# Earlier token gather for the next expert item, a single-engine evacuation of the expert output, and re-spaced vector work in the attention head loop

A Trainium2 kernel in raw Bass, reviewed for correctness before it was run.

## The reference

~~~python
import math
import jax, jax.numpy as jnp
from jax import lax
import numpy as np
D_MODEL = 1024
BATCH = 1
SEQ = 256
DEPTH = 2
ATTN_HEADS = 8
HEAD_DIM = 64
ATTN_WIDTH = ATTN_HEADS * HEAD_DIM
LRU_BLOCKS = 8
LRU_BLOCK_W = 64
LRU_WIDTH = LRU_BLOCKS * LRU_BLOCK_W
MIX_WIDTH = ATTN_WIDTH + LRU_WIDTH
IN_COLS = 3 * ATTN_WIDTH + 2 * LRU_WIDTH
DILATED_PAIRS = ((128, 1), (512, 4), (2048, 16))
Q_BLOCK = 128
ROT_DIM = HEAD_DIM // 4
ROPE_THETA = 500000.0
ATTN_SCALE = 1.0 / math.sqrt(HEAD_DIM)
NEG_INF = -1e30
CONV_W = 4
LRU_C = 8.0
D_FF = 3584
N_EXPERTS = 8
TOP_K = 2
N_DENSE = (DEPTH + 1) // 2
N_MOE = DEPTH // 2
RMS_EPS = 1e-6
kernel_name = "hymba_dilated_rglru_moe_trunk"
def rmsnorm(x, g):
    xf = x.astype(jnp.float32)
    var = jnp.mean(xf * xf, axis=-1, keepdims=True)
    return (xf * lax.rsqrt(var + RMS_EPS) * g.astype(jnp.float32)).astype(x.dtype)
def partial_rotary(t, positions):
    half = ROT_DIM // 2
    inv_freq = ROPE_THETA ** (-jnp.arange(half, dtype=jnp.float32) / half)
    ang = positions.astype(jnp.float32)[..., None] * inv_freq
    cos = jnp.cos(ang)[:, :, None, :]
    sin = jnp.sin(ang)[:, :, None, :]
    tf = t.astype(jnp.float32)
    t1 = tf[..., :half]
    t2 = tf[..., half:ROT_DIM]
    out = jnp.concatenate([t1 * cos - t2 * sin, t2 * cos + t1 * sin, tf[..., ROT_DIM:]], axis=-1)
    return out.astype(t.dtype)
def dilated_branch(q, k, v, window, dilation):
    B, S, H, Dh = q.shape
    L = S // dilation
    w_sub = window // dilation
    nb = -(-L // Q_BLOCK)
    Lp = nb * Q_BLOCK
    def to_sub(t):
        t = t.reshape(B, L, dilation, H, Dh).transpose(0, 2, 1, 3, 4)
        return jnp.pad(t, ((0, 0), (0, 0), (0, Lp - L), (0, 0), (0, 0)))
    qs, ks, vs = to_sub(q), to_sub(k), to_sub(v)
    blk = (B, dilation, nb, Q_BLOCK, H, Dh)
    qb = qs.reshape(blk)
    def band_keys(t):
        prev = jnp.pad(t, ((0, 0), (0, 0), (Q_BLOCK, 0), (0, 0), (0, 0)))[:, :, :Lp]
        return jnp.concatenate([prev.reshape(blk), t.reshape(blk)], axis=3)
    kb, vb = band_keys(ks), band_keys(vs)
    s = jnp.einsum('bgnqhd,bgnkhd->bgnhqk', qb, kb) * ATTN_SCALE
    qi = jnp.arange(Q_BLOCK)[:, None]
    kj = jnp.arange(2 * Q_BLOCK)[None, :]
    delta = Q_BLOCK + qi - kj
    band = (delta >= 0) & (delta <= w_sub)
    blk_id = jnp.arange(nb)[:, None, None]
    valid = band[None] & ((blk_id > 0) | (kj[None] >= Q_BLOCK))
    s = jnp.where(valid[None, None, :, None], s, NEG_INF)
    m = jnp.max(s, axis=-1, keepdims=True)
    p = jnp.exp(s - m)
    den = jnp.sum(p, axis=-1)
    o = jnp.einsum('bgnhqk,bgnkhd->bgnqhd', p, vb)
    o = o / jnp.swapaxes(den, -1, -2)[..., None]
    lse = jnp.swapaxes(m[..., 0] + jnp.log(den), -1, -2)
    o = o.reshape(B, dilation, Lp, H, Dh)[:, :, :L].transpose(0, 2, 1, 3, 4).reshape(B, S, H, Dh)
    lse = lse.reshape(B, dilation, Lp, H)[:, :, :L].transpose(0, 2, 1, 3).reshape(B, S, H)
    return o, lse
def dilated_mixture_attention(q, k, v):
    qf, kf, vf = q.astype(jnp.float32), k.astype(jnp.float32), v.astype(jnp.float32)
    outs, lses = [], []
    for window, dilation in DILATED_PAIRS:
        o, lse = dilated_branch(qf, kf, vf, window, dilation)
        outs.append(o)
        lses.append(lse)
    w = jax.nn.softmax(jnp.stack(lses, axis=0), axis=0)
    o = jnp.sum(w[..., None] * jnp.stack(outs, axis=0), axis=0)
    return o.astype(q.dtype)
def causal_dwconv(u, w, b):
    S = u.shape[1]
    up = jnp.pad(u, ((0, 0), (CONV_W - 1, 0), (0, 0)))
    y = b
    for tap in range(CONV_W):
        y = y + up[:, tap:tap + S] * w[tap]
    return y
def rg_lru(u, w_r, b_r, w_i, b_i, lam):
    B, S, _ = u.shape
    uf = u.astype(jnp.float32)
    ub = uf.reshape(B, S, LRU_BLOCKS, LRU_BLOCK_W)
    r = jax.nn.sigmoid(jnp.einsum('bsgi,gij->bsgj', ub, w_r.astype(jnp.float32)).reshape(B, S, -1)
                       + b_r.astype(jnp.float32))
    i = jax.nn.sigmoid(jnp.einsum('bsgi,gij->bsgj', ub, w_i.astype(jnp.float32)).reshape(B, S, -1)
                       + b_i.astype(jnp.float32))
    log_a = -LRU_C * r * jax.nn.softplus(-lam.astype(jnp.float32))
    a = jnp.exp(log_a)
    mult = jnp.sqrt(-jnp.expm1(2.0 * log_a))
    bterm = mult * i * uf
    def combine(left, right):
        a1, b1 = left
        a2, b2 = right
        return a1 * a2, a2 * b1 + b2
    _, h = lax.associative_scan(combine, (a, bterm), axis=1)
    return h.astype(u.dtype)
def swiglu(t, wg, wu, wd):
    return (jax.nn.silu(t @ wg) * (t @ wu)) @ wd
def moe_ffn(h, router_w, wg, wu, wd):
    B, S, D = h.shape
    t = h.reshape(-1, D)
    logits = t.astype(jnp.float32) @ router_w.astype(jnp.float32)
    vals, idx = lax.top_k(logits, TOP_K)
    probs = jax.nn.softmax(vals, axis=-1)
    gates = jnp.sum(jax.nn.one_hot(idx, N_EXPERTS, dtype=jnp.float32) * probs[..., None], axis=1)
    y = jnp.zeros(t.shape, jnp.float32)
    for e in range(N_EXPERTS):
        y = y + gates[:, e:e + 1] * swiglu(t, wg[e], wu[e], wd[e]).astype(jnp.float32)
    return y.astype(h.dtype).reshape(B, S, D)
def setup_inputs(seed: int = 0) -> dict:
    key = jax.random.key(seed)
    ks = jax.random.split(key, 26)
    f32 = jnp.float32
    def nrm(k, shape, fan_in):
        return jax.random.normal(k, shape, f32) * (fan_in ** -0.5)
    def gain(k, shape):
        return 1.0 + 0.02 * jax.random.normal(k, shape, f32)
    x = jax.random.normal(ks[0], (BATCH, SEQ, D_MODEL), f32)
    offset = jax.random.randint(ks[1], (BATCH, 1), 0, 4096, dtype=jnp.int32)
    positions = (offset + jnp.arange(SEQ, dtype=jnp.int32)[None, :]).astype(jnp.int32)
    u = jax.random.uniform(ks[2], (DEPTH, LRU_WIDTH), f32, 0.9, 0.999)
    a0 = u ** (1.0 / LRU_C)
    lru_lambda = jnp.log(a0) - jnp.log1p(-a0)
    return {
        "x": x,
        "positions": positions,
        "pre_mix_g": gain(ks[3], (DEPTH, D_MODEL)),
        "w_in": nrm(ks[4], (DEPTH, D_MODEL, IN_COLS), D_MODEL),
        "conv_w": nrm(ks[5], (DEPTH, CONV_W, LRU_WIDTH), CONV_W),
        "conv_b": 0.02 * jax.random.normal(ks[6], (DEPTH, LRU_WIDTH), f32),
        "w_rgate": nrm(ks[7], (DEPTH, LRU_BLOCKS, LRU_BLOCK_W, LRU_BLOCK_W), LRU_BLOCK_W),
        "b_rgate": 0.02 * jax.random.normal(ks[8], (DEPTH, LRU_WIDTH), f32),
        "w_igate": nrm(ks[9], (DEPTH, LRU_BLOCKS, LRU_BLOCK_W, LRU_BLOCK_W), LRU_BLOCK_W),
        "b_igate": 0.02 * jax.random.normal(ks[10], (DEPTH, LRU_WIDTH), f32),
        "lru_lambda": lru_lambda,
        "attn_out_g": gain(ks[11], (DEPTH, ATTN_WIDTH)),
        "lru_out_g": gain(ks[12], (DEPTH, LRU_WIDTH)),
        "w_out": nrm(ks[13], (DEPTH, MIX_WIDTH, D_MODEL), MIX_WIDTH),
        "post_mix_g": gain(ks[14], (DEPTH, D_MODEL)),
        "pre_ffn_g": gain(ks[15], (DEPTH, D_MODEL)),
        "post_ffn_g": gain(ks[16], (DEPTH, D_MODEL)),
        "dense_w_gate": nrm(ks[17], (N_DENSE, D_MODEL, D_FF), D_MODEL),
        "dense_w_up": nrm(ks[18], (N_DENSE, D_MODEL, D_FF), D_MODEL),
        "dense_w_down": nrm(ks[19], (N_DENSE, D_FF, D_MODEL), D_FF),
        "router_w": nrm(ks[20], (N_MOE, D_MODEL, N_EXPERTS), D_MODEL),
        "moe_w_gate": nrm(ks[21], (N_MOE, N_EXPERTS, D_MODEL, D_FF), D_MODEL),
        "moe_w_up": nrm(ks[22], (N_MOE, N_EXPERTS, D_MODEL, D_FF), D_MODEL),
        "moe_w_down": nrm(ks[23], (N_MOE, N_EXPERTS, D_FF, D_MODEL), D_FF),
    }
def reference(x, positions, pre_mix_g, w_in, conv_w, conv_b, w_rgate, b_rgate, w_igate, b_igate,
              lru_lambda, attn_out_g, lru_out_g, w_out, post_mix_g, pre_ffn_g, post_ffn_g,
              dense_w_gate, dense_w_up, dense_w_down, router_w, moe_w_gate, moe_w_up, moe_w_down):
    B, S, _ = x.shape
    c1 = ATTN_WIDTH
    c2 = 2 * ATTN_WIDTH
    c3 = 3 * ATTN_WIDTH
    c4 = 3 * ATTN_WIDTH + LRU_WIDTH
    for l in range(DEPTH):
        h = rmsnorm(x, pre_mix_g[l])
        z = h @ w_in[l]
        q = z[..., :c1].reshape(B, S, ATTN_HEADS, HEAD_DIM)
        k = z[..., c1:c2].reshape(B, S, ATTN_HEADS, HEAD_DIM)
        v = z[..., c2:c3].reshape(B, S, ATTN_HEADS, HEAD_DIM)
        u = z[..., c3:c4]
        g = z[..., c4:]
        q = partial_rotary(q, positions)
        k = partial_rotary(k, positions)
        attn = dilated_mixture_attention(q, k, v).reshape(B, S, ATTN_WIDTH)
        uc = causal_dwconv(u, conv_w[l], conv_b[l])
        rec = rg_lru(uc, w_rgate[l], b_rgate[l], w_igate[l], b_igate[l], lru_lambda[l])
        rec = jax.nn.gelu(g) * rec
        mixed = jnp.concatenate([rmsnorm(attn, attn_out_g[l]), rmsnorm(rec, lru_out_g[l])], axis=-1)
        x = x + rmsnorm(mixed @ w_out[l], post_mix_g[l])
        h = rmsnorm(x, pre_ffn_g[l])
        if l % 2 == 0:
            j = l // 2
            f = swiglu(h, dense_w_gate[j], dense_w_up[j], dense_w_down[j])
        else:
            j = l // 2
            f = moe_ffn(h, router_w[j], moe_w_gate[j], moe_w_up[j], moe_w_down[j])
        x = x + rmsnorm(f, post_ffn_g[l])
    return x
_drawn_inputs = setup_inputs
def setup_inputs(seed=0):
    import zlib
    import numpy as np
    out = dict(_drawn_inputs(seed))
    spreads = {}
    factors = {'b_rgate': 8.0, 'b_igate': 8.0}
    for name, (base, spread) in spreads.items():
        noise = np.random.default_rng([zlib.crc32(name.encode()), seed]).standard_normal(out[name].shape)
        drawn = base * np.exp(spread * noise) if base else spread * noise
        out[name] = __import__('jax').numpy.asarray(drawn.astype(out[name].dtype))
    for name, factor in factors.items():
        out[name] = (out[name] * factor).astype(out[name].dtype)
    return out
~~~

## The kernel before

This version passed the check below.

Parts that the change does not touch are left out, as marked.

~~~python
from contextlib import ExitStack
import math
import numpy as np
import concourse.bass as bass
from concourse import mybir
F32 = mybir.dt.float32
F32R = mybir.dt.float32r
I32 = mybir.dt.int32
ALU = mybir.AluOpType
ACT = mybir.ActivationFunctionType
AX_X = mybir.AxisListType.X
P = 128
T = 256
TT = T // P
D = 1024
DK = D // P
LAYERS = 2
HEADS, DH = 8, 64
AW = HEADS * DH
LW = 512
LJ = LW // P
ROT = DH // 4
HALF = ROT // 2
TAPS = 4
FF = 3584
EXPERTS = 8
EPS = 1e-6
NEG = -1e30
SCALE = 1.0 / math.sqrt(DH)
UCOLS = 2048
HCOLS = UCOLS // 2
RING = 7
AHEAD = 7
FC = UCOLS // DK
NCH = FF // FC
FPC = FC // P
EC = 512
ENC = FF // EC
ETC = EC // P
C = 128
NCHUNK = -(-T // C)
NCAND = (NCHUNK - 1) * EXPERTS
NEXTRA = (2 * T - 1) // C
NITEM = EXPERTS + NEXTRA
IN_ORDER = [6, 7, 8, 9, 0, 1, 2, 3, 4, 5]
OUT_ORDER = [2, 3, 0, 1]
# ... lines 47 to 58 left out
DENSE_UNITS = dense_units()
EXPERT_UNITS = expert_units()
NEU = len(EXPERT_UNITS)
PRE = []
# ... lines 63 to 67 left out
NPRE = len(PRE)
assert NEU % RING == 0 and (2 * NEU) % AHEAD == 0
PRE_AT = {u: n for n, u in enumerate(PRE)}
PARAM_COLS = [("conv_w", LAYERS * LJ * TAPS),
# ... lines 72 to 74 left out
CONST_COLS = [("ident", P), ("tri", P), ("iota", P), ("mask", T), ("inv_freq", HALF),
# ... lines 76 to 82 left out
PAR, NPAR = columns(PARAM_COLS)
CON, NCON = columns(CONST_COLS)
# ... lines 85 to 103 left out
PRE_MIX, ATTN, POST_MIX, PRE_FFN, POST_FFN = range(5)
def stat(layer, which, tt):
    return (layer * 5 + which) * TT + tt
def build(nc, x, positions, consts, params, gains, gate_blocks, in_units, out_units,
          dense_gate, dense_up, dense_down, moe_gate, moe_up, moe_down, out):
    with ExitStack() as ctx:
        def sb(name, shape, dt=F32):
            return ctx.enter_context(nc.sbuf_tensor(name, shape, dt))
        def sem(name):
            return ctx.enter_context(nc.semaphore(name))
# ... lines 114 to 180 left out
        psum = ctx.enter_context(nc.psum_tensor("psum", [P, 8, 512], F32))
        ps = [psum[:, i, :] for i in range(8)]
        NORM_BANKS = (0, 1, 6, 7)
        def cc(name, a=None, b=None):
            lo, hi = CON[name]
            return con[:, lo + (a or 0):(lo + b) if b is not None else hi]
        def pc(name, i):
            lo, _ = PAR[name]
            return par[:, lo + i:lo + i + 1]
# ... lines 190 to 256 left out
        top_diff = sem("top_diff")
        exp_diff = sem("exp_diff")
        mask_ready = sem("mask_ready")
        slots_mm = sem("slots_mm")
        routed = sem("routed")
        pick_ready = sem("pick_ready")
        pick_g_ready = sem("pick_g_ready")
        pick_tr = sem("pick_tr")
        pick_gT_ready = sem("pick_gT_ready")
        gathered = sem("gathered")
        tok_hi_ready = sem("tok_hi_ready")
        tok_ready = sem("tok_ready")
        ye_dve = sem("ye_dve")
        ye_act = sem("ye_act")
        comb_ready = sem("comb_ready")
        comb_added = sem("comb_added")
        dve_chain = sem("dve_chain")
        stored = sem("stored")
        block = ctx.enter_context(nc.Block())
        @block.sync
        def _(sync):
            sync.dma_start(xs[:, 0, :], x[0]).then_inc(x_loaded[0], 16)
            sync.dma_start(xs[:, 1, :], x[1]).then_inc(x_loaded[1], 16)
            sync.dma_start(gain[:, 0, :], gains[0:1].partition_broadcast(P)).then_inc(pre_gain_loaded, 16)
            sync.dma_start(con[:, :], consts).then_inc(consts_loaded, 16)
            sync.dma_start(par[:, :], params).then_inc(params_loaded, 16)
            source = {"gate": dense_gate, "up": dense_up, "down": dense_down}
            for n, (kind, layer, i) in enumerate(PRE):
                if n >= RING:
# ... lines 286 to 294 left out
            def item_loads(item, expert, units=EXPERT_UNITS):
                for n, (kind, c, i) in enumerate(units):
                    sync.wait_ge(lo_ready, item * (2 * NEU) + 2 * (NPRE + n - RING + 1))
                    sync.dma_start(ring[:, (NPRE + n) % RING, :],
                                   source_e[kind][expert, 2 * c + i]).then_inc(unit_loaded[(NPRE + n) % RING], 16)
            with sync.Fori(0, EXPERTS) as item:
                item_loads(item, item)
# ... lines 302 to 308 left out
            for tt in range(TT):
                sync.wait_ge(x_updated, TT * (2 * LAYERS - 1) + tt + 1)
                sync.dma_start(out[tt], xs[:, tt, :]).then_inc(stored, 16)
            sync.wait_ge(stored, 16 * TT)
# ... lines 313 to 329 left out
        def _(pe):
# ... lines 331 to 356 left out
            def channels(n, bank, layer=None):
                for s in range(2):
# ... lines 359 to 361 left out
                    for j in range(2):
                        w = cols(half_at(2 * n + s), j * P, P, FC)
                        for k in range(4):
                            mm = product(ps[bank + j][:, 0:T], w(k), hT(4 * s + k),
                                         start=(s == 0 and k == 0), stop=(s == 1 and k == 3))
                    mm.then_inc(half_done, 1)
            def tokens(n, bank, at, halves=(0, 1)):
                for s in halves:
                    pe.wait_ge(lo_ready, 2 * n + s + 1)
                    w = cols(half_at(2 * n + s), 0, FC, FC)
                    for tt in range(TT):
                        for k in range(4):
                            mm = product(ps[bank + tt][:, at * FC:(at + 1) * FC],
                                         hT(4 * s + k, tt * P, (tt + 1) * P), w(k),
                                         start=(s == 0 and k == 0), stop=(s == 1 and k == 3))
                    mm.then_inc(half_done, 1)
            def last_rows(n, stationary):
                pe.wait_ge(lo_ready, 2 * n + 2)
                for tt in range(TT):
                    for s in range(2):
# ... lines 382 to 384 left out
                        if tt == TT - 1:
                            mm.then_inc(half_done, 1)
                    if tt == 0:
                        mm.then_inc(tile0_done, 1)
            def mixer(layer):
# ... lines 390 to 425 left out
                pe.wait_ge(qkT_ready, 2 * (layer + 1))
                pe.wait_ge(rmsR_ready, layer + 1)
                def scores(h):
                    if h >= 2:
# ... lines 430 to 461 left out
                def project(n, s, k):
                    pe.wait_ge(lo_ready, 2 * n + s + 1)
                    for tt in range(TT):
                        for half in range(2):
                            w = cols(half_at(2 * n + s), half * 512, 512, D)(0)
                            mm = product(ps[2 + 2 * tt + half], hT(k, tt * P, (tt + 1) * P), w,
                                         start=(k == LJ), stop=False)
                    mm.then_inc(half_done, 1)
                pe.wait_ge(mixR_ready, layer + 1)
                for i in range(3):
# ... lines 472 to 485 left out
            def dense():
                norm_transposes(0, PRE_FFN)
                for n, (kind, c) in enumerate(DENSE_UNITS):
# ... lines 489 to 499 left out
                    for s in range(2):
# ... lines 501 to 511 left out
                        else:
                            at = T * (kind == "up")
                            for f in range(FPC):
                                w = cols(half_at(2 * n + s), f * P, P, FC)
                                for k in range(4):
                                    mm = product(ps[bank + f][:, at:at + T], w(k), hT(4 * s + k),
                                                 start=(s == 0 and k == 0), stop=(s == 1 and k == 3))
                        mm.then_inc(half_done, 1)
            mixer(0)
            dense()
# ... lines 522 to 539 left out
            pe.matmul(ps[4][:, 2 * EXPERTS:3 * EXPERTS], ones[:, :], mask_te[:, 1, :],
                      start=False, stop=True).then_inc(slots_mm, 1)
            def gather(b):
                for k in range(4):
                    for tt in range(TT):
# ... lines 545 to 547 left out
                mm.then_inc(gathered, 1)
            pe.wait_ge(pick_ready, 1)
            gather(0)
            gather(1)
            pe.wait_ge(routed, 1)
            extras = pe.value_load(extra_i[0:1, 0:1], min_val=0, max_val=NEXTRA)
            with pe.Fori(0, extras + EXPERTS) as item:
                def turn_prod(c):
                    pe.wait_ge(prod_ready, item * ENC + (NCH + c + 1))
                    for f in range(ETC):
                        mm = pe.transpose(ps[6][:, f * C:(f + 1) * C], prod[:, c % 2, f * P:(f + 1) * P], ident)
                    mm.then_inc(prod_tr, 1)
                for n, (kind, c, i) in enumerate(EXPERT_UNITS):
                    if (kind, c) == ("gate", 0):
                        pe.wait_ge(tok_ready, item * 2 + (i + 1))
                    if (kind, c, i) == ("gate", 1, 0):
                        pe.wait_ge(comb_added, item * 4 + 1)
                    if (kind, c, i) == ("up", c, 0) and c >= 1:
                        turn_prod(c - 1)
                    if (kind, c, i) == ("down", ENC - 2, 1):
                        turn_prod(ENC - 1)
                    if kind == "down" and i == 0:
                        pe.wait_ge(act_ready, item * ENC + (NCH + c + 1))
                    for s in range(2):
                        h = 2 * (NPRE + n) + s
                        pe.wait_ge(lo_ready, item * (2 * NEU) + (h + 1))
                        if kind == "down":
                            f = 2 * i + s
                            a = (act_hi[:, f, (c % 2) * P:(c % 2 + 1) * P], act_lo[:, f, (c % 2) * P:(c % 2 + 1) * P])
                            for half in range(2):
                                w = cols(half_at(h), half * 512, 512, D)(0)
                                mm = product(ps[4 + half], a, w, start=(c == 0 and f == 0),
                                             stop=(c == ENC - 1 and f == ETC - 1))
                        else:
                            w = cols(half_at(h), 0, EC, EC)
                            for k in range(2):
                                kk = 4 * i + 2 * s + k
                                mm = product(ps[2 * (c % 2) + (kind == "up")], hT(kk, 0, C), w(k),
                                             start=(kk == 0), stop=(kk == DK - 1))
                        mm.then_inc(half_done, 1)
                    if (kind, c, i) == ("down", 0, 1):
                        pe.wait_ge(pick_g_ready, item + 1)
                        for tt in range(TT):
                            mm = pe.transpose(ps[7][:, tt * P:(tt + 1) * P], pick_g[:, tt, :], ident)
                        mm.then_inc(pick_tr, 1)
                pe.wait_ge(pick_ready, item + 2)
                gather(0)
                pe.wait_ge(pick_gT_ready, item + 1)
                pe.wait_ge(ye_dve, item + 1)
                pe.wait_ge(ye_act, item + 1)
                for o, bank in enumerate((2, 3, 6, 7)):
                    tt, half = o // 2, o % 2
                    pe.matmul(ps[bank], pick_gT[:, tt * P:(tt + 1) * P],
                              ye[:, half * 512:(half + 1) * 512], start=True, stop=True).then_inc(comb_ready, 1)
                gather(1)
        @block.scalar
        def _(act):
            act.dma_start(pos_i[:, :], positions).then_inc(pos_loaded, 16)
            def load_layer(layer):
                if layer == 0:
                    act.wait_ge(cleared, 2)
                else:
                    act.wait_ge(gates_mm, LJ * layer)
                act.dma_start(gain[:, 1:3, :], gains[LAYERS * 2 + 2 * layer:LAYERS * 2 + 2 * layer + 2]
                              .partition_broadcast(P)).then_inc(gain_loaded, 16)
                for h in range(2):
                    act.dma_start(blocks[h * 64:(h + 1) * 64, :, :, h * 64:(h + 1) * 64],
# ... lines 615 to 619 left out
            def split_hi(h, item=None):
# ... lines 621 to 626 left out
                if h >= AHEAD:
                    act.wait_ge(half_done, done)
                act.activation(w_hi[:, h % AHEAD, :], ring[:, n % RING, (h % 2) * HCOLS:(h % 2 + 1) * HCOLS],
                               ACT.Copy).then_inc(hi_ready, 1)
            def keep_up(units, halves=AHEAD):
                while split_next[0] < 2 * units + halves:
# ... lines 633 to 649 left out
            def norm_hi(layer, which):
                n = 2 * layer + (which == PRE_FFN)
                for b, bank in enumerate(NORM_BANKS):
# ... lines 653 to 655 left out
                    act.activation(hT_hi[:, 2 * b:2 * b + 2, :], ps[bank].rearrange("p (a t) -> p a t", a=2),
                                   ACT.Copy).then_inc(hT_hi_ready, 1)
            def small_functions():
                act.wait_ge(params_loaded, 16)
                a, b = PAR["router_w"]
                act.activation(rw_hi[:, :, :], par[:, a:b].rearrange("p (k e) -> p k e", k=DK),
                               ACT.Copy).then_inc(rw_hi_ready, 1)
                act.wait_ge(angles_ready, 1)
                act.activation(cs[:, :, :, :], small[:, 2:4, :, :], ACT.Sin).then_inc(cs_ready, 1)
# ... lines 665 to 667 left out
            def mixer(layer):
# ... lines 669 to 675 left out
                for i in range(2):
                    act.wait_ge(half_done, 2 * (first + i + 1))
                    act.activation(u_pad[:, 2 * i:2 * i + 2, TAPS - 1:], psum[:, 2 * i:2 * i + 2, 0:T],
                                   ACT.Copy).then_inc(u_evac, 1)
                    keep_up(first + i + 1)
                for i in range(2):
                    act.wait_ge(half_done, 2 * (first + i + 3))
                    act.activation(lru_g[:, 2 * i:2 * i + 2, :], psum[:, 4 + 2 * i:6 + 2 * i, 0:T],
                                   ACT.Gelu_apprx_tanh).then_inc(gelu_ready, 1)
                    keep_up(first + i + 3)
                act.wait_ge(sp_ready, 1)
                for j in range(LJ):
# ... lines 688 to 690 left out
                    act.activation(lru_b[:, j, :], bank[:, T:2 * T], ACT.Sigmoid,
                                   bias=pc("b_igate", layer * LJ + j)).then_inc(sigmoids, 1)
                act.wait_ge(sigmoids, LJ * (layer + 1))
                for j in range(LJ):
# ... lines 695 to 704 left out
                act.wait_ge(rec_ready, layer + 1)
                act.activation(lru_d[:, :, :], lru_y[:, :, :], ACT.Square).then_inc(rec2_ready, 1)
                for i in range(7, 10):
                    keep_up(first + i)
                act.wait_ge(ssR_ready, layer + 1)
                act.activation(lru_b[:, 0, :], ps[0][:, 0:T], ACT.Sqrt, bias=eps[:, :],
                               scale=1.0 / LW).then_inc(rmsR_ready, 1)
                for i, (bank, hi) in enumerate(((4, q_hi), (6, k_hi))):
                    act.wait_ge(qk_tr, 4 * layer + 2 * (i + 1))
                    act.activation(hi[:, :, :],
                                   psum[:, bank:bank + 2, :].rearrange("p b (a t) -> p (b a) t", a=2),
                                   ACT.Copy).then_inc(qkT_hi_ready, 1)
                act.wait_ge(half_done, 2 * (first + 10))
                act.activation(v_at, psum[:, 2:4, :], ACT.Copy).then_inc(v_evac, 1)
                for h in range(HEADS):
                    if h == 2:
                        act.wait_ge(mixR_f32, layer + 1)
                        act.activation(hT_hi[:, LJ:DK, :], lru_y[:, :, :], ACT.Copy).then_inc(mixR_hi, 1)
                    act.wait_ge(masked_ready, HEADS * layer + h + 1)
                    for tt, c in enumerate((slice(0, P), slice(P, 3 * P))):
                        ins = act.activation(probs[:, h % 2, c], masked[:, h % 2, c], ACT.Exp, scale=SCALE,
                                             bias=negmax[:, h % 2, 2 + tt:3 + tt], accum_out=den[:, h, tt:tt + 1])
                    ins.then_inc(probs_ready, 1)
                for tt in range(TT):
                    act.wait_ge(o_ready, TT * layer + tt + 1)
                    sumsq(stat(layer, ATTN, tt), o_at[:, tt, :])
                keep_up(first + 10)
                keep_up(first + 11)
                for b in range(2):
                    act.wait_ge(o_tr, 2 * layer + b + 1)
                    for k in (2 * b, 2 * b + 1):
                        ins = act.activation(hT_hi[:, k, :], ps[b][:, (k % 2) * T:(k % 2 + 1) * T], ACT.Identity,
                                             scale=pc("attn_out_g", layer * LJ + k))
                    ins.then_inc(mixA_hi, 1)
                keep_up(first + 12)
                keep_up(first + 13)
                act.wait_ge(tile0_done, 2 * layer + 1)
                sumsq(stat(layer, POST_MIX, 0), tokens_of(0))
                act.wait_ge(half_done, 2 * (first + 14))
                sumsq(stat(layer, POST_MIX, 1), tokens_of(1))
                sumsq_x(layer, PRE_FFN)
# ... lines 746 to 751 left out
            for n, (kind, c) in enumerate(DENSE_UNITS):
                if kind == "up":
                    act.wait_ge(half_done, 2 * (n0 + n + 1))
                    bank = (0, 6)[c % 2]
                    act.activation(silu[:, c % 2, :].rearrange("p (f t) -> p f t", f=FPC), psum[:, bank:bank + 2, 0:T],
                                   ACT.Silu).then_inc(silu_ready, 1)
                if n + 1 < len(DENSE_UNITS):
                    keep_up(n0 + n + 1)
                if kind == "up":
                    act.wait_ge(prod_ready, c + 1)
                    act.activation(act_hi[:, FPC * (c % 2):FPC * (c % 2 + 1), :],
                                   prod[:, c % 2, :].rearrange("p (f t) -> p f t", f=FPC),
                                   ACT.Copy).then_inc(act_hi_ready, 1)
            act.wait_ge(tile0_done, 2)
            sumsq(stat(0, POST_FFN, 0), tokens_of(0))
            act.wait_ge(half_done, 2 * (n0 + len(DENSE_UNITS)))
            sumsq(stat(0, POST_FFN, 1), tokens_of(1))
            sumsq_x(1, PRE_MIX)
            mixer(1)
            act.wait_ge(top_diff, 1)
            act.activation(top[:, 3, :], top[:, 2, :], ACT.Exp).then_inc(exp_diff, 1)
            def tok_hi(first, banks=(0, 1)):
                for b in banks:
                    act.wait_ge(gathered, first + (b + 1))
                    act.activation(hT_hi[:, 4 * b:4 * b + 4, 0:C], ps[b].rearrange("p (k c) -> p k c", k=4),
                                   ACT.Copy).then_inc(tok_hi_ready, 1)
            tok_hi(0)
            act.wait_ge(routed, 1)
            extras = act.value_load(extra_i[0:1, 0:1], min_val=0, max_val=NEXTRA)
            with act.Fori(0, extras + EXPERTS) as item:
                def turned_hi(c):
                    act.wait_ge(prod_tr, item * ENC + (c + 1))
                    act.activation(act_hi[:, :, (c % 2) * P:(c % 2 + 1) * P], ps[6].rearrange("p (f c) -> p f c", f=ETC),
                                   ACT.Copy).then_inc(act_hi_ready, 1)
                for n, (kind, c, i) in enumerate(EXPERT_UNITS):
                    if kind == "up" and i == 1:
                        act.wait_ge(half_done, item * (2 * NEU) + 2 * (NPRE + n + 1))
                        act.activation(silu[:, c % 2, :], ps[2 * (c % 2)], ACT.Silu).then_inc(silu_ready, 1)
                    if kind == "gate" and i == 1 and c >= 1:
                        turned_hi(c - 1)
                    if (kind, c, i) == ("down", ENC - 2, 0):
                        turned_hi(ENC - 1)
                    if (kind, c, i) == ("down", 0, 1):
                        act.wait_ge(pick_tr, item + 1)
                        act.activation(pick_gT, ps[7][:, 0:T], ACT.Copy).then_inc(pick_gT_ready, 1)
                    if (kind, c, i) == ("down", ENC - 1, 1):
                        act.wait_ge(half_done, item * (2 * NEU) + 2 * (NPRE + NEU))
                        act.activation(ye[:, 512:D], ps[5], ACT.Copy).then_inc(ye_act, 1)
                    for s in range(2):
                        split_hi(2 * (NPRE + n) + s + AHEAD, item)
                tok_hi(item * 2 + 2)
            for tt in range(TT):
                act.wait_ge(comb_added, (extras + EXPERTS) * 4 + (2 * tt - 1))
                sumsq(stat(1, POST_FFN, tt), y_sum[:, tt, :])
        @block.vector
        def _(dve):
            links = [0]
            def link(ins):
                links[0] += 1
                ins.then_inc(dve_chain, 1)
                dve.wait_ge(dve_chain, links[0])
            split_next = [0]
            def split_lo(h, item=None):
                ready = h + 1 if item is None else item * (2 * NEU) + (h + 1)
                dve.wait_ge(hi_ready, ready)
                dve.tensor_tensor(w_lo[:, h % AHEAD, :],
# ... lines 818 to 919 left out
            def mixer(layer):
# ... lines 921 to 930 left out
                for j in range(LJ):
# ... lines 932 to 935 left out
                    for t in range(1, TAPS):
                        ins = dve.scalar_tensor_tensor(out=lru_y[:, j, :], in0=u_pad[:, j, t:t + T], scalar=w[t],
                                                       in1=lru_y[:, j, :], op0=ALU.mult, op1=ALU.add)
                        if t < TAPS - 1:
                            link(ins)
                    ins.then_inc(conv_ready, 1)
                    if j % 2 == 1:
                        keep_up(first + j // 2 + 1)
# ... lines 944 to 957 left out
                dve.wait_ge(gelu_ready, 2 * (layer + 1))
                dve.tensor_tensor(lru_y[:, :, :], lru_a[:, :, :], lru_g[:, :, :], ALU.mult).then_inc(rec_ready, 1)
                keep_up(first + 6)
                dve.wait_ge(half_done, 2 * (first + 6))
                dve.tensor_copy(qk[:, :, 0:AW], psum[:, 4:6, :]).then_inc(qk_evac, 1)
                keep_up(first + 7)
                keep_up(first + 8)
                dve.wait_ge(half_done, 2 * (first + 8))
                dve.tensor_copy(qk[:, :, AW:2 * AW], psum[:, 6:8, :]).then_inc(qk_evac, 1)
                dve.wait_ge(qk_evac, 2 * (layer + 1))
                dve.wait_ge(rec_ready, layer + 1)
                for tt in range(TT):
                    if layer == 0:
                        dve.wait_ge(cs_ready, 1)
                    rotate(layer, tt)
                keep_up(first + 9)
                for i, (bank, hi, lo) in enumerate(((4, q_hi, q_lo), (6, k_hi, k_lo))):
                    dve.wait_ge(qkT_hi_ready, 2 * layer + i + 1)
                    minus(lo[:, :, :], psum[:, bank:bank + 2, :].rearrange("p b (a t) -> p (b a) t", a=2),
                          hi[:, :, :]).then_inc(qkT_ready, 1)
                def lru_normalised():
                    dve.wait_ge(rmsR_ready, layer + 1)
                    link(dve.reciprocal(lru_b[:, 1, :], lru_b[:, 0, :]))
                    for j in range(LJ):
                        ins = dve.scalar_tensor_tensor(out=lru_y[:, j, :], in0=lru_y[:, j, :],
                                                       scalar=pc("lru_out_g", layer * LJ + j), in1=lru_b[:, 1, :],
                                                       op0=ALU.mult, op1=ALU.mult)
                    ins.then_inc(mixR_f32, 1)
                def mask_head(h):
                    dve.wait_ge(scores_ready, HEADS * layer + h + 1)
                    if h >= 2:
                        dve.wait_ge(probs_ready, HEADS * layer + h - 1)
                    dve.tensor_tensor_reduce(masked[:, h % 2, 0:P], ps[h % 2][:, 0:P], cc("mask", P, T), 1.0, 3 * NEG,
                                             ALU.add, ALU.max, negmax[:, h % 2, 0:1])
                    link(dve.tensor_tensor_reduce(masked[:, h % 2, P:3 * P], ps[h % 2][:, P:3 * P], cc("mask"), 1.0,
                                                  3 * NEG, ALU.add, ALU.max, negmax[:, h % 2, 1:2]))
                    dve.tensor_scalar(negmax[:, h % 2, 2:4], negmax[:, h % 2, 0:2], -SCALE, None,
                                      ALU.mult).then_inc(masked_ready, 1)
                def turned(h):
                    dve.wait_ge(probs_tr, HEADS * layer + h + 1)
                    if h >= 2:
                        dve.wait_ge(pv_done, HEADS * layer + h - 1)
                    dve.tensor_copy(probsT[:, h % 2, :], ps[4 + h % 2][:, 0:3 * P]).then_inc(probsT_ready, 1)
                for h in range(HEADS + 1):
                    if h < HEADS:
                        mask_head(h)
                    if h >= 1:
                        turned(h - 1)
                    if h == 1:
                        lru_normalised()
                    if h == 6 and layer == LAYERS - 1:
                        dve.memset(y_sum[:, :, :], 0.0).then_inc(comb_added, 1)
                    if h == 4:
                        dve.wait_ge(mixR_f32, layer + 1)
                        dve.wait_ge(mixR_hi, layer + 1)
                        minus(hT_lo[:, LJ:DK, :], lru_y[:, :, :], hT_hi[:, LJ:DK, :]).then_inc(mixR_ready, 1)
                dve.wait_ge(probs_ready, HEADS * (layer + 1))
                link(dve.reciprocal(rden[:, :, :], den[:, :, :]))
                dve.wait_ge(pv_done, HEADS * (layer + 1))
                for tt in range(TT):
                    dve.tensor_tensor(o_at[:, tt, :].rearrange("p (h d) -> p h d", d=DH),
                                      ps[6 + tt].rearrange("p (h d) -> p h d", d=DH),
                                      rden[:, :, tt:tt + 1].to_broadcast([P, HEADS, DH]),
                                      ALU.mult).then_inc(o_ready, 1)
                for tt in range(TT):
# ... lines 1023 to 1028 left out
                for b in range(2):
                    dve.wait_ge(mixA_hi, 2 * layer + b + 1)
                    for k in (2 * b, 2 * b + 1):
                        ins = dve.scalar_tensor_tensor(out=hT_lo[:, k, :], in0=ps[b][:, (k % 2) * T:(k % 2 + 1) * T],
                                                       scalar=pc("attn_out_g", layer * LJ + k),
                                                       in1=hT_hi[:, k, :].bitcast(F32),
                                                       op0=ALU.mult, op1=ALU.subtract)
                    ins.then_inc(mixA_ready, 1)
                keep_up(first + 12)
                keep_up(first + 13)
# ... lines 1039 to 1044 left out
            for n, (kind, c) in enumerate(DENSE_UNITS):
                if kind == "up":
                    bank = (0, 6)[c % 2]
                    dve.wait_ge(silu_ready, c + 1)
                    two = [v[:, c % 2, :].rearrange("p (f t) -> p f t", f=FPC) for v in (prod, silu)]
                    dve.tensor_tensor(two[0], two[1], psum[:, bank:bank + 2, T:2 * T], ALU.mult).then_inc(prod_ready, 1)
                if n + 1 < len(DENSE_UNITS):
                    keep_up(n0 + n + 1)
# ... lines 1053 to 1087 left out
            def one_hots(dst, item, gated, done):
                for tt in range(TT):
                    g = item_gate[:, tt, bass.ds(item, 1)] if gated else None
                    ins = dve.tensor_scalar(dst[:, tt, :], cc("iota", 0, C), item_slot[:, tt, bass.ds(item, 1)], g,
                                            ALU.is_equal, *([ALU.mult] if gated else []))
                ins.then_inc(done, 1)
            one_hots(pick, 0, False, pick_ready)
            def tok_lo(first, banks=(0, 1)):
                for b in banks:
                    dve.wait_ge(tok_hi_ready, first + (b + 1))
# ... lines 1098 to 1108 left out
            link(dve.tensor_tensor(is_cand[:, :, :], cand[:, 2, :].unsqueeze(1).to_broadcast(per_item),
                                   cc("nth").unsqueeze(2).to_broadcast(per_item), ALU.is_equal))
            link(dve.tensor_tensor(cand_work[:, 0, :, :], is_cand[:, :, :],
                                   cc("cand_e").unsqueeze(1).to_broadcast(per_item), ALU.mult))
            link(dve.tensor_reduce(extra_f[:, 1:], cand_work[:, 0, :, :], AX_X, ALU.add))
            dve.tensor_copy(extra_i[:, :], extra_f[:, :]).then_inc(routed, 1)
            for tt in range(TT):
                link(dve.tensor_tensor(by_chunk(cand[:, 3, :]), slot[:, tt, :].unsqueeze(1).to_broadcast(chunks),
                                       by_chunk(cc("chunk0")), ALU.subtract))
                link(dve.tensor_tensor(cand_work[:, 0, :, :], is_cand[:, :, :],
                                       cand[:, 3, :].unsqueeze(1).to_broadcast(per_item), ALU.mult))
                link(dve.tensor_reduce(item_slot[:, tt, EXPERTS:NITEM], cand_work[:, 0, :, :], AX_X, ALU.add))
            tok_lo(0)
            dve.wait_ge(exp_diff, 1)
            link(dve.tensor_scalar(top[:, 4, :], top[:, 3, :], 1.0, None, ALU.add))
            link(dve.reciprocal(top[:, 5, :], top[:, 4, :]))
            link(dve.tensor_tensor(top[:, 4, :], top[:, 3, :], top[:, 5, :], ALU.mult))
            dve.tensor_tensor(lg[:, 4, :, :], lg[:, 1, :, :], col(5), ALU.mult)
            link(dve.tensor_tensor(lg[:, 5, :, :], lg[:, 3, :, :], col(4), ALU.mult))
            link(dve.tensor_tensor(gates[:, :, :], lg[:, 4, :, :], lg[:, 5, :, :], ALU.add))
            link(dve.tensor_copy(item_gate[:, :, 0:EXPERTS], gates[:, :, :]))
            for tt in range(TT):
                for m in range(NCHUNK - 1):
                    ins = dve.tensor_tensor(cand_work[:, tt, :, m * EXPERTS:(m + 1) * EXPERTS],
                                            is_cand[:, :, m * EXPERTS:(m + 1) * EXPERTS],
                                            gates[:, tt, :].unsqueeze(1).to_broadcast([P, NEXTRA, EXPERTS]), ALU.mult)
                link(ins)
                link(dve.tensor_reduce(item_gate[:, tt, EXPERTS:NITEM], cand_work[:, tt, :, :], AX_X, ALU.add))
            dve.wait_ge(routed, 1)
            extras = dve.value_load(extra_i[0:1, 0:1], min_val=0, max_val=NEXTRA)
            with dve.Fori(0, extras + EXPERTS) as item:
                def turned_lo(c):
                    dve.wait_ge(act_hi_ready, item * ENC + (NCH + c + 1))
                    minus(act_lo[:, :, (c % 2) * P:(c % 2 + 1) * P], ps[6].rearrange("p (f c) -> p f c", f=ETC),
                          act_hi[:, :, (c % 2) * P:(c % 2 + 1) * P]).then_inc(act_ready, 1)
                for n, (kind, c, i) in enumerate(EXPERT_UNITS):
                    if kind == "up" and i == 1:
                        dve.wait_ge(silu_ready, item * ENC + (NCH + c + 1))
                        dve.tensor_tensor(prod[:, c % 2, :], silu[:, c % 2, :], ps[2 * (c % 2) + 1],
                                          ALU.mult).then_inc(prod_ready, 1)
                    if kind == "gate" and i == 1 and c >= 1:
                        turned_lo(c - 1)
                    if (kind, c, i) == ("gate", 1, 0):
                        dve.wait_ge(gathered, item * 2 + 2)
                        one_hots(pick_g, item, True, pick_g_ready)
                    if (kind, c, i) == ("gate", 3, 0):
                        one_hots(pick, item + 1, False, pick_ready)
                    if (kind, c, i) == ("down", ENC - 2, 0):
                        turned_lo(ENC - 1)
                    if (kind, c, i) == ("down", ENC - 1, 1):
                        dve.wait_ge(half_done, item * (2 * NEU) + 2 * (NPRE + NEU))
                        dve.tensor_copy(ye[:, 0:512], ps[4]).then_inc(ye_dve, 1)
                    for s in range(2):
                        split_lo(2 * (NPRE + n) + s + AHEAD, item)
                tok_lo(item * 2 + 2, (0,))
                for o, bank in enumerate((2, 3, 6, 7)):
                    tt, half = o // 2, o % 2
                    dst = y_sum[:, tt, half * 512:(half + 1) * 512]
                    dve.wait_ge(comb_ready, item * 4 + (o + 1))
                    dve.tensor_tensor(dst, dst, ps[bank], ALU.add).then_inc(comb_added, 1)
                tok_lo(item * 2 + 2, (1,))
            dve.wait_ge(comb_added, (extras + EXPERTS) * 4 + 1)
            post_norm(1, POST_FFN, lambda tt: y_sum[:, tt, :])
def kernel(**inputs):
    import concourse.bacc as bacc
    from concourse.bass_utils import run_bass_kernel_spmd
    a = {k: np.asarray(v) for k, v in inputs.items()}
    keep = np.ascontiguousarray
    def per_partition(v, pieces):
        return v.reshape(LAYERS, pieces, P).transpose(2, 0, 1).reshape(P, LAYERS * pieces)
    parts = {n: per_partition(a[n], LJ)
             for n, _ in PARAM_COLS if n not in ("conv_w", "router_w")}
    parts["conv_w"] = a["conv_w"].reshape(LAYERS, TAPS, LJ, P).transpose(3, 0, 2, 1).reshape(P, -1)
    parts["router_w"] = a["router_w"].reshape(DK, P, EXPERTS).transpose(1, 0, 2).reshape(P, -1)
    def columns_in_units(w):
# ... lines 1184 to 1212 left out
    args = {n: nc.dram_tensor(n, v.shape, mybir.dt.from_np(v.dtype), kind="ExternalInput").ap()
            for n, v in arrays.items()}
    args["out"] = nc.dram_tensor("out", (TT, P, D), F32, kind="ExternalOutput").ap()
# ... lines 1216 to 1219 left out
~~~

## The change

The change shortens the tail of each expert item. The first half of the next item's token gather moves in front of the last product transpose, and its hi/lo split happens while the last down-projection chunk runs. ScalarE evacuates the whole expert output in one instruction under one semaphore, which frees VectorE. In the attention head loop, the LRU normalisation, the `y_sum` clear and the residual split are spread over different heads, and the first `tok_lo(0)` moves behind the gate arithmetic so that VectorE does not stall on it.

~~~diff
--- before.py
+++ after.py
@@ -265,10 +265,9 @@
         pick_gT_ready = sem("pick_gT_ready")
         gathered = sem("gathered")
         tok_hi_ready = sem("tok_hi_ready")
         tok_ready = sem("tok_ready")
-        ye_dve = sem("ye_dve")
-        ye_act = sem("ye_act")
+        ye_ready = sem("ye_ready")
         comb_ready = sem("comb_ready")
         comb_added = sem("comb_added")
         dve_chain = sem("dve_chain")
         stored = sem("stored")
@@ -564,8 +563,11 @@
                         pe.wait_ge(comb_added, item * 4 + 1)
                     if (kind, c, i) == ("up", c, 0) and c >= 1:
                         turn_prod(c - 1)
                     if (kind, c, i) == ("down", ENC - 2, 1):
+                        pe.wait_ge(silu_ready, item * ENC + (NCH + ENC))
+                        pe.wait_ge(pick_ready, item + 2)
+                        gather(0)
                         turn_prod(ENC - 1)
                     if kind == "down" and i == 0:
                         pe.wait_ge(act_ready, item * ENC + (NCH + c + 1))
                     for s in range(2):
@@ -589,18 +591,15 @@
                         pe.wait_ge(pick_g_ready, item + 1)
                         for tt in range(TT):
                             mm = pe.transpose(ps[7][:, tt * P:(tt + 1) * P], pick_g[:, tt, :], ident)
                         mm.then_inc(pick_tr, 1)
-                pe.wait_ge(pick_ready, item + 2)
-                gather(0)
+                gather(1)
                 pe.wait_ge(pick_gT_ready, item + 1)
-                pe.wait_ge(ye_dve, item + 1)
-                pe.wait_ge(ye_act, item + 1)
+                pe.wait_ge(ye_ready, item + 1)
                 for o, bank in enumerate((2, 3, 6, 7)):
                     tt, half = o // 2, o % 2
                     pe.matmul(ps[bank], pick_gT[:, tt * P:(tt + 1) * P],
                               ye[:, half * 512:(half + 1) * 512], start=True, stop=True).then_inc(comb_ready, 1)
-                gather(1)
         @block.scalar
         def _(act):
             act.dma_start(pos_i[:, :], positions).then_inc(pos_loaded, 16)
             def load_layer(layer):
@@ -716,9 +715,9 @@
                                    ACT.Copy).then_inc(qkT_hi_ready, 1)
                 act.wait_ge(half_done, 2 * (first + 10))
                 act.activation(v_at, psum[:, 2:4, :], ACT.Copy).then_inc(v_evac, 1)
                 for h in range(HEADS):
-                    if h == 2:
+                    if h == 5:
                         act.wait_ge(mixR_f32, layer + 1)
                         act.activation(hT_hi[:, LJ:DK, :], lru_y[:, :, :], ACT.Copy).then_inc(mixR_hi, 1)
                     act.wait_ge(masked_ready, HEADS * layer + h + 1)
                     for tt, c in enumerate((slice(0, P), slice(P, 3 * P))):
@@ -790,17 +789,20 @@
                     if kind == "gate" and i == 1 and c >= 1:
                         turned_hi(c - 1)
                     if (kind, c, i) == ("down", ENC - 2, 0):
                         turned_hi(ENC - 1)
+                    if (kind, c, i) == ("down", ENC - 1, 0):
+                        tok_hi(item * 2 + 2, (0,))
                     if (kind, c, i) == ("down", 0, 1):
                         act.wait_ge(pick_tr, item + 1)
                         act.activation(pick_gT, ps[7][:, 0:T], ACT.Copy).then_inc(pick_gT_ready, 1)
                     if (kind, c, i) == ("down", ENC - 1, 1):
                         act.wait_ge(half_done, item * (2 * NEU) + 2 * (NPRE + NEU))
-                        act.activation(ye[:, 512:D], ps[5], ACT.Copy).then_inc(ye_act, 1)
+                        act.activation(ye, psum[:, 4:6, :].rearrange("p a b -> p (a b)"),
+                                       ACT.Copy).then_inc(ye_ready, 1)
                     for s in range(2):
                         split_hi(2 * (NPRE + n) + s + AHEAD, item)
-                tok_hi(item * 2 + 2)
+                tok_hi(item * 2 + 2, (1,))
             for tt in range(TT):
                 act.wait_ge(comb_added, (extras + EXPERTS) * 4 + (2 * tt - 1))
                 sumsq(stat(1, POST_FFN, tt), y_sum[:, tt, :])
         @block.vector
@@ -974,16 +976,8 @@
                 for i, (bank, hi, lo) in enumerate(((4, q_hi, q_lo), (6, k_hi, k_lo))):
                     dve.wait_ge(qkT_hi_ready, 2 * layer + i + 1)
                     minus(lo[:, :, :], psum[:, bank:bank + 2, :].rearrange("p b (a t) -> p (b a) t", a=2),
                           hi[:, :, :]).then_inc(qkT_ready, 1)
-                def lru_normalised():
-                    dve.wait_ge(rmsR_ready, layer + 1)
-                    link(dve.reciprocal(lru_b[:, 1, :], lru_b[:, 0, :]))
-                    for j in range(LJ):
-                        ins = dve.scalar_tensor_tensor(out=lru_y[:, j, :], in0=lru_y[:, j, :],
-                                                       scalar=pc("lru_out_g", layer * LJ + j), in1=lru_b[:, 1, :],
-                                                       op0=ALU.mult, op1=ALU.mult)
-                    ins.then_inc(mixR_f32, 1)
                 def mask_head(h):
                     dve.wait_ge(scores_ready, HEADS * layer + h + 1)
                     if h >= 2:
                         dve.wait_ge(probs_ready, HEADS * layer + h - 1)
@@ -1002,13 +996,20 @@
                     if h < HEADS:
                         mask_head(h)
                     if h >= 1:
                         turned(h - 1)
-                    if h == 1:
-                        lru_normalised()
-                    if h == 6 and layer == LAYERS - 1:
+                    if h == 2:
+                        dve.wait_ge(rmsR_ready, layer + 1)
+                        link(dve.reciprocal(lru_b[:, 1, :], lru_b[:, 0, :]))
+                    if h == 3:
+                        for j in range(LJ):
+                            ins = dve.scalar_tensor_tensor(out=lru_y[:, j, :], in0=lru_y[:, j, :],
+                                                           scalar=pc("lru_out_g", layer * LJ + j),
+                                                           in1=lru_b[:, 1, :], op0=ALU.mult, op1=ALU.mult)
+                        ins.then_inc(mixR_f32, 1)
+                    if h == 4 and layer == LAYERS - 1:
                         dve.memset(y_sum[:, :, :], 0.0).then_inc(comb_added, 1)
-                    if h == 4:
+                    if h == 6:
                         dve.wait_ge(mixR_f32, layer + 1)
                         dve.wait_ge(mixR_hi, layer + 1)
                         minus(hT_lo[:, LJ:DK, :], lru_y[:, :, :], hT_hi[:, LJ:DK, :]).then_inc(mixR_ready, 1)
                 dve.wait_ge(probs_ready, HEADS * (layer + 1))
@@ -1117,9 +1118,8 @@
                                        by_chunk(cc("chunk0")), ALU.subtract))
                 link(dve.tensor_tensor(cand_work[:, 0, :, :], is_cand[:, :, :],
                                        cand[:, 3, :].unsqueeze(1).to_broadcast(per_item), ALU.mult))
                 link(dve.tensor_reduce(item_slot[:, tt, EXPERTS:NITEM], cand_work[:, 0, :, :], AX_X, ALU.add))
-            tok_lo(0)
             dve.wait_ge(exp_diff, 1)
             link(dve.tensor_scalar(top[:, 4, :], top[:, 3, :], 1.0, None, ALU.add))
             link(dve.reciprocal(top[:, 5, :], top[:, 4, :]))
             link(dve.tensor_tensor(top[:, 4, :], top[:, 3, :], top[:, 5, :], ALU.mult))
@@ -1133,8 +1133,9 @@
                                             is_cand[:, :, m * EXPERTS:(m + 1) * EXPERTS],
                                             gates[:, tt, :].unsqueeze(1).to_broadcast([P, NEXTRA, EXPERTS]), ALU.mult)
                 link(ins)
                 link(dve.tensor_reduce(item_gate[:, tt, EXPERTS:NITEM], cand_work[:, tt, :, :], AX_X, ALU.add))
+            tok_lo(0)
             dve.wait_ge(routed, 1)
             extras = dve.value_load(extra_i[0:1, 0:1], min_val=0, max_val=NEXTRA)
             with dve.Fori(0, extras + EXPERTS) as item:
                 def turned_lo(c):
@@ -1154,20 +1155,18 @@
                     if (kind, c, i) == ("gate", 3, 0):
                         one_hots(pick, item + 1, False, pick_ready)
                     if (kind, c, i) == ("down", ENC - 2, 0):
                         turned_lo(ENC - 1)
-                    if (kind, c, i) == ("down", ENC - 1, 1):
-                        dve.wait_ge(half_done, item * (2 * NEU) + 2 * (NPRE + NEU))
-                        dve.tensor_copy(ye[:, 0:512], ps[4]).then_inc(ye_dve, 1)
+                    if (kind, c, i) == ("down", ENC - 1, 0):
+                        tok_lo(item * 2 + 2, (0,))
                     for s in range(2):
                         split_lo(2 * (NPRE + n) + s + AHEAD, item)
-                tok_lo(item * 2 + 2, (0,))
+                tok_lo(item * 2 + 2, (1,))
                 for o, bank in enumerate((2, 3, 6, 7)):
                     tt, half = o // 2, o % 2
                     dst = y_sum[:, tt, half * 512:(half + 1) * 512]
                     dve.wait_ge(comb_ready, item * 4 + (o + 1))
                     dve.tensor_tensor(dst, dst, ps[bank], ALU.add).then_inc(comb_added, 1)
-                tok_lo(item * 2 + 2, (1,))
             dve.wait_ge(comb_added, (extras + EXPERTS) * 4 + 1)
             post_norm(1, POST_FFN, lambda tt: y_sum[:, tt, :])
 def kernel(**inputs):
     import concourse.bacc as bacc
~~~

## The check

The check is the build for the chip, then a run in the instruction-level simulator with its race detector on. The run must end, and the outputs must be finite and agree with the reference within bounds. The ways it can end:

A. it passes
B. a data race: two accesses to the same memory (SBUF, PSUM or DRAM) that nothing orders, a PSUM bank conflict among them
C. a semaphore race: a wait that different increments can meet, or an increment or clear that is not ordered with a wait and can change what the wait sees
D. deadlock or hang: instructions wait on each other for ever, whether the build finds the cycle, the simulator stops, or the run times out
E. NaN or inf turns up in an output or on the way
F. wrong values: finite, but they differ from the reference by more than the check allows
G. a read of memory that was never written or still holds another tile's data, or an access out of bounds
H. the build refuses the kernel: no space, an operand or instruction that the hardware rules do not allow, or a check of the builder such as low-precision accumulation
I. the chip stops the program with an error

## The review, before the run

Constants: `ENC` = 7, `NCH` = 14, `NEU` = 42, and splits run `AHEAD` = 7 halves ahead. The unit list is elided. The existing hooks imply that gate 6 and up 6 come before down 5, and that down 6 is last.

**Bank 0, early `gather(0)`.** This is the riskiest move. Bank 0 last held gate 6, whose only reader is ACT's Silu. PE now waits `silu_ready >= item*7 + 21`, which is exactly the Silu of c = 6: 14 from dense, then 7 per item. DVE's product reads bank 1, not bank 0. The previous item's reads of bank 0 ended before gate 0, through `tok_ready`.

**Bank 1, `gather(1)`.** Up 6 is read by DVE's product. `turn_prod(6)` waits for that `prod_ready` earlier on PE, so the later write is safe.

**`pick`.** DVE rewrites it at ("gate", 3, 0), after waiting `gathered >= item*2+2` at ("gate", 1, 0). That covers both previous gathers. PE still waits `pick_ready >= item+2` before reading.

**`hT_hi`, `hT_lo` blocks 0–3.** They are now overwritten during down 6. Their readers on PE are gate and up products only, and all precede `gather(0)` there. ACT waits `gathered >= item*2+3`, and DVE waits `tok_hi_ready >= item*2+3`. Down reads `act_hi` and `act_lo` instead.

**Token counts.** The prologue gives 2 each of `gathered`, `tok_hi_ready` and `tok_ready`; each item adds 2, block 0 then block 1. The next item's gate 0 waits `tok_ready` for `2*item+3` and then `2*item+4`, which match.

**Deadlock in the tail.** Let n be down 5, unit 0.
- Before ACT blocks there on `turned_hi(6)`, halves through 2n+6 are split. PE can therefore finish unit 0, gather, and run `turn_prod(6)`.
- ACT's wait at down 6, unit 0 is already met, because `gather(0)` precedes that transpose.
- Half 2n+7, the last that down 6 needs, is split right after `turned_hi(6)`. ACT's full `half_done` wait can be met.
- PE issues `gather(1)` before `ye_ready`. ACT writes `ye` before waiting for `gather(1)`. There is no cycle.
- DVE's final `tok_lo` needs only `gather(1)` and ACT. The combine adds follow.

**`ye` and banks 4–5.** ACT reads both after all `half_done` increments. PE waits `ye_ready >= item+1` before the combine and before the next down 0. Rewriting `ye` is ordered after the previous combine by PE order plus `half_done`. The merged view is 1024 contiguous floats; `psum[:, 2:4, :]` is an existing two-bank read.

**Combine banks 2, 3, 6, 7.** They are released by `prod_ready`, `act_ready` and `pick_gT_ready`. Reuse is still guarded by `comb_added >= item*4+1`. The Trainium skill's PSUM page makes a same-bank overlap of two engines an error; none was found.

**Head loop.** DVE produces `mixR_f32` at h = 3, ACT consumes it at h = 5, and DVE waits `mixR_hi` at h = 6. DVE's earlier steps need only probabilities through head 5. ACT head 5 needs `masked_ready` of DVE step 5. The waits run forward. The reciprocal keeps its `link`, so the same-engine read-after-write hazard on the skill's VectorE page is covered.

**`y_sum`.** The clear still gives the first `comb_added`. PE's gate 1 wait orders it before the first add, through `comb_ready`.

**Prologue.** ACT needs `top_diff` and the gathers, not `tok_lo`. Moving `tok_lo(0)` past the `exp_diff` wait closes no cycle.

**Least trusted place.** The `y_sum` clear at h = 4 now precedes the last read of `lru_y` at h = 6, and allocations are elided. Sharing storage there would corrupt data. `y_sum` is [P, 2, 1024] against four-by-256 LRU buffers, so sharing looks unlikely. Bare `ye` as an operand matches `v_at` and `pick_gT`.

Numerics and shapes are otherwise unchanged.

Chances: A 86%, B 5%, C 1%, D 3%, E 0.5%, F 2%, G 1%, H 1%, I 0.5%.
Forecast: A

## The result

The version passed the check.

## Why

No earlier try or reduced run of this change is shown. The pass settles the outcome, and the reasons below come from the code.

**Bank 0 under the early `gather(0)`.** This is the tightest new overlap. Bank 0 holds gate chunk 6 until ScalarE's Silu reads it. PE now waits `pe.wait_ge(silu_ready, item * ENC + (NCH + ENC))`, which is 21 in item 0: 14 increments from the dense layer and seven from the item. That is exactly the Silu of chunk 6.

A count one lower would be met by chunk 5's Silu. The split lead does not fill the gap. Call down 5's first unit n. The latest half PE needs before the gather is 2n+1, and ScalarE splits it before the Silu of chunk 6. The `prod_ready` wait in `turn_prod(ENC - 1)` would cover the Silu too, but it comes after the gather.

**Bank 1 and token storage.** `gather(1)` follows `turn_prod(6)`, whose `prod_ready` wait ends the product's read of bank 1. The token halves written during down 6 were last read by gate and up products, which precede the gather on PE. The down products read `act_hi` and `act_lo` instead.

**Counts.** `gathered`, `tok_hi_ready` and `tok_ready` each reach 2 before the loop and gain 2 per item, block 0 first. The next item's gate waits of 2·item+3 and 2·item+4 therefore match. VectorE's `gathered` wait still covers both earlier gathers before it rewrites `pick`.

**Order lost by moving `gather(1)`.** The last `gathered` increment no longer comes after the combine matmuls. Nothing in the printed code depended on that. `pick_gT` is rewritten only after the next `pick_tr`, and `ye` only after all of the next item's `half_done` increments. Both are raised by later PE instructions.

**`ye`.** One ScalarE copy reads banks 4 and 5 after the item's last `half_done`. One `ye_ready` increment per item matches `item + 1`. PE waits for it before the combine, and so before the next item's down 0 writes those banks.

**Tail progress.** ScalarE has split halves through 2n+6 before it blocks in `turned_hi(6)`, so PE can reach the gather and the transpose. Half 2n+7, the item's last, follows that call. ScalarE's block-0 `tok_hi` comes later, when its gather has already been issued.

**Attention heads.** VectorE produces `mixR_f32` in step 3, ScalarE waits for it before head 5's exponentials, and VectorE waits for `mixR_hi` in step 6. If the products had been placed in step 6, VectorE's `turned(5)`, earlier in that step, would have needed head 5's probabilities. ScalarE would have been waiting for `mixR_f32` before making them, and the two would have hung.

**`y_sum`.** The clear now precedes the last reads of `lru_y`. The pass gives no sign that the two share storage, though the allocations are left out.

The evidence does not settle how many extra items this input produced. Other values of `extras` are not run, although every wait printed in the item loops of PE, ScalarE and VectorE is linear in `item`. The bodies of `gather` and `tok_lo` are partly left out, and no timing is shown.

## On a chip

The Trainium skill's PSUM page says that two engines touching one bank and quadrant at once raise an error on the chip and can return wrong data, so the closer packing of gathers, copies and combine reads in PSUM rests there on the same semaphore waits. The code orders every shared bank that could be traced, but nothing shown is a run on a chip, and whether the change saves time is not run.

## The review in hindsight

The forecast was right. The deciding step was working out the early gather with numbers: "14 from dense, then 7 per item" shows that the new `silu_ready` wait names chunk 6's Silu exactly, and the next sentence, "DVE's product reads bank 1, not bank 0", rules out a second reader of that bank. The second was the tail count, which found that half 2n+7 is the last the item needs and is split just after `turned_hi(6)`.

The place of least trust was fairly chosen. The clear of `y_sum` did move ahead of reads of `lru_y`, and the allocations are left out, so the text alone could not close it.

There is one small omission. The review did not ask what the old `gather(1)`, issued after the combine, had been ordering. It covered `ye` but not `pick_gT`, which stays safe because ScalarE rewrites it only after the next `pick_tr`.

## What to carry to other kernels

When work is moved ahead of an instruction that used to wait, list the readers that this wait covered and check by count that the waits ahead of the moved work cover the last reader on each engine, as `silu_ready` does here for the one reader of gate 6 in bank 0. When an increment moves ahead of other work on its engine, look for consumers that had relied on it to cover that work as well. When a producer and consumer are re-spaced in a loop that two engines share, check that the producing step, and everything before it on its engine, needs nothing the consumer makes after its own wait.
